# A change to a kernel

A Trainium2 kernel in raw Bass. Each change is traced through the code before it is run; then its result is given, and at the end why.

## The inputs

From the reference program:

~~~python
D_MODEL = 1024
BATCH = 1
SEQ = 256
DEPTH = 1
N_MEM = 256
HEAD_DIM = 64
FOX_HEADS = D_MODEL // HEAD_DIM
FOX_W = FOX_HEADS * HEAD_DIM
SB_HEADS = D_MODEL // HEAD_DIM
SB_W = SB_HEADS * HEAD_DIM
LRU_W = D_MODEL
LRU_BLOCKS = D_MODEL // HEAD_DIM
LRU_BW = LRU_W // LRU_BLOCKS
LRU_CONV = 4
LRU_C = 8.0
MEM_HEADS = 4
MEM_HD = D_MODEL // MEM_HEADS
MEM_W = MEM_HEADS * MEM_HD
N_BRANCH = 4
BRANCH_W = D_MODEL
D_FF = ((8 * D_MODEL // 3 + 255) // 256) * 256
FFN_CONV = 3
Q_BLOCK = 128
EPS = 1e-6
N_IN = 3 * FOX_W + FOX_HEADS + 2 * LRU_W + 3 * SB_W + MEM_W + N_BRANCH * D_MODEL
DEPTH_2 = 2
GRID_W = 64
CTX_LEN = 256
N_HEADS = 8
N_KV_HEADS = 2
HEAD_DIM_2 = 128
Q_PER_KV = N_HEADS // N_KV_HEADS
ROPE_THETA = 10000.0
GLA_HEADS = 4
GLA_DK = D_MODEL // 2 // GLA_HEADS
GLA_DV = D_MODEL // GLA_HEADS
GLA_RANK = 16
GLA_TAU = 16.0
GLA_CHUNK = 64
CONV_CH = D_MODEL
CONV_WIDTH = 31
D_FF_2 = -(-8 * D_MODEL // (3 * 256)) * 256
ALPHA = (2.0 * DEPTH_2) ** 0.25
def setup_inputs(seed=0):
    out = dict(first_inputs(seed))
    for name, value in second_inputs(seed + 1).items():
        if name != "x":
            out[name + "_2"] = value
    return out
def setup_inputs(seed=0):
    import zlib
    import numpy as np
    out = dict(_drawn_inputs(seed))
    spreads = {}
    factors = {'attn_norm_g': 6.676,
     'mem_norm_g': 8.0,
     'fox_q_norm_g': 8.0,
     'fox_k_norm_g': 8.0,
     'lru_conv_b': 5.65,
     'lru_b_a': 8.0,
     'lru_b_x': 8.0,
     'mem_q_norm_g': 8.0,
     'mem_k_norm_g': 8.0,
     'b_gate': 8.0,
     'ffn_norm_g': 4.93,
     'ffn_conv_b': 8.0,
     'ctx_2': 8.0,
     'c_ctx_2': 8.0,
     'b_ada_2': 6.706,
     'q_norm_2': 8.0,
     'k_norm_2': 8.0,
     'w_att_o_2': 7.4,
     'gla_w_a2_2': 8.0,
     'gla_b_a_2': 8.0,
     'gla_norm_2': 8.0,
     'conv_b_dw_2': 8.0,
     'conv_ln_g_2': 8.0,
     'conv_ln_b_2': 8.0}
    for name, (base, spread) in spreads.items():
        noise = np.random.default_rng([zlib.crc32(name.encode()), seed]).standard_normal(out[name].shape)
        drawn = base * np.exp(spread * noise) if base else spread * noise
        out[name] = jnp.asarray(drawn.astype(out[name].dtype))
    for name, factor in factors.items():
        out[name] = (out[name] * factor).astype(out[name].dtype)
    return out
~~~

## The kernel

This version passes the check below. Parts that the changes do not touch are left out, as marked.

~~~python
from contextlib import ExitStack
import numpy as np
import concourse.bass as bass
from concourse import mybir
F32 = mybir.dt.float32
BF16 = mybir.dt.bfloat16
U32 = mybir.dt.uint32
ALU = mybir.AluOpType
ACT = mybir.ActivationFunctionType
AX = mybir.AxisListType.X
P = 128
D = 1024
KC = D // P
S = 256
T2 = 2 * S
CTX = slice(0, S)
XS = slice(S, T2)
# ... lines 18 to 24 left out
SLOTS = 8
# ... lines 26 to 31 left out
CONV = 31
PAD = CONV // 2
ACT_SET_SIGMOID = 2
ACT_SET_LN_EXP = 6
WORKERS = 3
# ... lines 37 to 49 left out
ADA_AT, ADA_SLOT_OF, ADA_KEPT = ada_plan()
# ... lines 51 to 107 left out
    def sem(self, name):
        if name not in self.sems:
            self.sems[name] = self.ctx.enter_context(self.nc.semaphore(name))
        return self.sems[name]
class Step:
    def __init__(self, tally, plan, number, turn, counting=True):
        self.tally, self.plan, self.number, self.turn = tally, plan, number, turn
        self.counting = counting
        self.made = {}
        self.layer = plan[number][1]
        kind = plan[number][0]
        self.attends = not kind.endswith("_first")
        self.projects = not kind.endswith("_last")
        self.now = plan[number - 1][2] if kind.endswith("_last") else turn
        self.next = 0 if kind.endswith("_first") else turn + 1
    def start(self, name):
        counts = self.tally.counted.get(name, {})
        base = int(name in self.tally.primed) + sum(self.plan[p][2] * n for p, n in counts.items() if p < self.number)
        return self.turn * counts.get(self.number, 0) + base
    def unit(self, name):
        return 16 if name.startswith("loaded") else 1
    def done(self, name, k=0):
        return self.tally.sem(name), (self.start(name) + (k + 1)) * self.unit(name)
    def before(self, name, k=0):
        if self.number == min(self.tally.counted.get(name, {self.number: 0})):
            self.tally.seen.setdefault("primed", {})[name] = 1
        return self.tally.sem(name), (self.start(name) + k) * self.unit(name)
    def earlier(self, name, k):
        counts = self.tally.counted.get(name, {})
        n = int(name in self.tally.primed) + sum(self.plan[p][2] * n for p, n in counts.items() if p < self.number)
        return self.tally.sem(name), max(1, n - k)
    def so_far(self, name):
        return self.tally.sem(name), self.start(name) + self.made.get(name, 0)
    def tick(self, name):
        self.made[name] = self.made.get(name, 0) + 1
        if self.counting:
            row = self.tally.seen.setdefault(name, {})
            row[self.number] = row.get(self.number, 0) + 1
        return self.tally.sem(name), self.unit(name)
def program(nc, params, consts, stream, ada, cond, x_in, mem_in, ctx_in, out, counted):
    plan = phases()
    with ExitStack() as ctx:
        tally = Tally(nc, ctx, counted)
        def sb(name, *shape):
            return ctx.enter_context(nc.sbuf_tensor(name, [P, *shape], F32))
        X = sb("X", KC, T2)
        H = sb("H", KC, T2)
# ... lines 155 to 160 left out
        slots = sb("W", SLOTS, KC, P)
        W = [slots[:, u] for u in range(SLOTS)]
# ... lines 163 to 168 left out
        bank = [ctx.enter_context(nc.psum_tensor(f"bank{b}", [P, 512], F32)) for b in range(8)]
# ... lines 170 to 178 left out
        def work(at, *shape):
            n = int(np.prod(shape))
            v = WORK[:, at:at + n]
            if len(shape) == 2:
                v = v.rearrange("p (a b) -> p a b", a=shape[0])
            return v
# ... lines 185 to 204 left out
        def run(engine, bodies, prologue=None, ahead=(), heads=None):
            for number, (kind, layer, turns, _) in enumerate(plan):
                if number and (kind, layer) not in ahead:
                    engine.wait_ge(tally.sem("phase_done"), WORKERS * number)
# ... lines 209 to 229 left out
                engine.drain().then_inc(tally.sem("phase_done"), 1)
# ... lines 231 to 343 left out
        padded = work(0, 2, S + 2 * PAD)
        conv_sg = work(1024, T2)
        sg2 = work(1536, 2, T2)
        sg_conv = work(1024, KC, T2)
# ... lines 348 to 350 left out
        conv_w = [[v[:, i * 512:(i + 1) * 512].rearrange("p (c m) -> p c m", m=P) for i in range(4)]
# ... lines 352 to 401 left out
        EVEN, ODD = slice(0, KC, 2), slice(1, KC, 2)
# ... lines 403 to 412 left out
        d_sum = [[tails[r][:, at:at + (3 if q == 2 else 4) * P].rearrange("p (c m) -> p c m", m=P)
                  for q, (r, at) in enumerate(row)] for row in places]
# ... lines 415 to 420 left out
        h_sum = [MXF[:, i * 512:(i + 1) * 512].rearrange("p (c t) -> p c t", c=KC // 2) for i in range(4)]
        q_sum = [[v[:, i * D:(i + 1) * D].rearrange("p (j c m) -> p j c m", j=2, c=KC // 2) for i in range(4)]
                 for v in (SQF, WORK[:, 2048:6144])]
# ... lines 424 to 430 stand in the diff
                               for i in range(2))
        up_even, up_odd = ([v[:, at:at + T2].rearrange("p (j t) -> p j t", j=2) for v in (WORK[:, 0:2048], MXF[:, 2048:4096])]
# ... lines 433 to 442 left out
        def _(sp):
# ... lines 444 to 450 left out
            for number, (kind, layer, turns, widths) in enumerate(plan):
# ... lines 452 to 456 left out
                for u, w in enumerate(widths):
                    slot = (u + shift) % SLOTS
                    if last_use[slot]:
                        sp.wait_ge(tally.sem("unit"), last_use[slot])
                    sp.dma_start(W[slot][:, 0:w // P, :], stream[first + u, :, 0:w]
                                 .rearrange("p (c m) -> p c m", m=P)).then_inc(*s.tick(f"loaded{slot}"))
# ... lines 463 to 470 left out
                if turns > 1:
                    with sp.Fori(1, turns) as turn:
                        for u, w in enumerate(widths):
                            sp.wait_ge(tally.sem("unit"), turn * n + (first - n + u + 1))
                            sp.dma_start(W[u][:, 0:w // P, :], stream[turn * n + (first + u), :, 0:w]
                                         .rearrange("p (c m) -> p c m", m=P)).then_inc(tally.sem(f"loaded{u}"), 16)
# ... lines 477 to 483 left out
            sp.wait_ge(tally.sem("phase_done"), WORKERS * len(plan))
            sp.wait_ge(tally.sem("stored"), 16 * KC)
        @block.tensor
        def _(pe):
            follows = [("ln_ffn", 1), ("ln_mixer", 1)]
            waiting = [("ln_mixer", 0), ("post_ffn", 0), ("post_mixer", 1), ("post_ffn", 1)]
            def project(s, u, out_ap, cols, src=H, k=KC, first=True, last=True, tick=True):
                pe.wait_ge(*s.done(f"loaded{u}"))
                for c in range(k):
                    m = pe.matmul(out_ap, W[u][:, c, :], src[:, c, cols], start=first and c == 0,
                                  stop=last and c == k - 1)
                if tick:
                    m.then_inc(*s.tick("unit"))
                return m
# ... lines 498 to 626 left out
                    pe.wait_ge(tally.sem("phase_done"), WORKERS * s.number)
# ... lines 628 to 751 left out
                        product(acc[p][j], tile(t, 2 + j)[:, ODD, :], moved(t, j, 3)).then_inc(*s.tick("unit"))
# ... lines 753 to 778 left out
                pe.wait_ge(tally.sem("phase_done"), WORKERS * s.number)
# ... lines 780 to 823 left out
                pe.wait_ge(tally.sem("phase_done"), WORKERS * s.number)
# ... lines 825 to 848 left out
                        pe.wait_ge(tally.sem("phase_done"), WORKERS * s.number)
# ... lines 850 to 881 left out
                        m.then_inc(*s.tick("unit" if h else "out_tile"))
# ... lines 883 to 915 left out
                pe.wait_ge(tally.sem("phase_done"), WORKERS * s.number)
# ... lines 917 to 998 left out
                        product(acc[p][j], tile(t, 2 + j)[:, ODD, :], h_sum[3]).then_inc(*s.tick("unit"))
# ... lines 1000 to 1138 left out
                        pe.wait_ge(tally.sem("phase_done"), WORKERS * s.number)
# ... lines 1140 to 1200 left out
                        pe.wait_ge(tally.sem("phase_done"), WORKERS * s.number)
# ... lines 1202 to 1217 left out
                    pe.wait_ge(tally.sem("phase_done"), WORKERS * s.number)
# ... lines 1219 to 1456 left out
            def conv_halves():
# ... lines 1458 to 1462 left out
                def open_pair(s, j, begins=False):
                    acc, top, cross = (bank[5 - 3 * j + i][:, 0:P] for i in range(3))
                    a, sums = W[3 * j], conv_w[j]
                    pe.wait_ge(*s.before(f"acc_taken{j}"))
                    pe.wait_ge(*s.done(f"loaded{3 * j}"))
                    if begins:
                        pe.wait_ge(*s.earlier("state1", 0))
                    product(acc, a[:, EVEN, :], H[:, EVEN, left], first=True).then_inc(*s.tick(f"p1{j}"))
                    if begins:
                        pe.wait_ge(*s.earlier("scored", 0))
                        pe.wait_ge(*s.before(f"mixed{j}"))
                        project(s, 3 * j + 1, bank[j][:, 0:S], XS, src=Y2[j], tick=False)
                        pe.wait_ge(*s.earlier("r_taken", 0))
                        pe.wait_ge(*s.earlier("head_rstd", 0))
                    pe.wait_ge(*s.before(f"first_taken{j}"))
# ... lines 1478 to 1491 stand in the diff
                        if begins and c == 0:
                            m.then_inc(*s.tick("unit"))
                    m.then_inc(*s.tick(f"v3{j}"))
                def mix(s, j):
                    pe.wait_ge(*s.before(f"mixed{j}"))
                    project(s, 3 * j + 1, bank[j][:, 0:S], XS, src=Y2[j])
                def close_pair(s, j):
                    acc, cross = bank[5 - 3 * j][:, 0:P], bank[7 - 3 * j][:, 0:P]
                    pe.wait_ge(tally.sem("t_summed"), CONV_SUMS + 4)
                    pe.wait_ge(*s.done(f"v3_held{j}"))
# ... lines 1502 to 1513 stand in the diff
                    mix(following, 0)
                return lambda s: open_pair(s, 0, begins=True), middle, rest
            def conv_strassen():
# ... lines 1517 to 1521 left out
                def open_pair(s, j, begins=False):
                    acc, top, cross = (bank[5 - 3 * j + i][:, 0:S] for i in range(3))
                    a, sums = W[3 * j], conv_w[j]
                    pe.wait_ge(*s.before(f"acc_taken{j}"))
                    pe.wait_ge(*s.done(f"loaded{3 * j}"))
                    if begins:
                        pe.wait_ge(*s.earlier("state1", 0))
                    product(acc, a[:, EVEN, :], H[:, EVEN, CTX], first=True).then_inc(*s.tick(f"p1{j}"))
                    pe.wait_ge(*s.before(f"first_taken{j}"))
                    if begins:
                        pe.wait_ge(*s.earlier("r_taken", 1))
                    product(top, a[:, ODD, :], H[:, ODD, CTX], first=True).then_inc(*s.tick(f"p2{j}"))
                    if begins:
                        pe.wait_ge(*s.earlier("head_rstd", 0))
                        pe.wait_ge(*s.before(f"mixed{j}"))
                        project(s, 3 * j + 1, bank[j][:, :], slice(0, T2), src=Y2[j], tick=False)
                        pe.wait_ge(*s.earlier("r_taken", 0))
                    pe.wait_ge(tally.sem("t_summed"), 2)
                    pe.wait_ge(*s.done(f"p1_held{j}"))
                    pe.wait_ge(*s.done(f"w_summed{j}", 2))
                    product(acc, sums[1], conv_t[1]).then_inc(*s.tick(f"v2{j}"))
                    pe.wait_ge(*s.before(f"cross_taken{j}"))
                    pe.wait_ge(*s.done(f"w_summed{j}", 3))
# ... lines 1545 to 1552 left out
                    m.then_inc(*s.tick(f"v3{j}"))
# ... lines 1554 to 1556 left out
                def close_pair(s, j):
                    acc, cross = bank[5 - 3 * j][:, 0:S], bank[7 - 3 * j][:, 0:S]
                    pe.wait_ge(tally.sem("t_summed"), 4)
                    pe.wait_ge(*s.done(f"v3_held{j}"))
                    pe.wait_ge(*s.done(f"loaded{3 * j + 2}"))
                    product(acc, W[3 * j + 2][:, ODD, :], conv_t[3]).then_inc(*s.tick("unit"))
                    pe.wait_ge(*s.done(f"corner_taken{j}"))
                    product(cross, conv_w[j][3], H[:, ODD, XS]).then_inc(*s.tick(f"c12{j}"))
                def rest(s):
                    close_pair(s, 0)
                    open_pair(s, 1)
                    mix(s, 1)
                    close_pair(s, 1)
                def middle(s, following):
                    rest(s)
                    open_pair(following, 0)
                    mix(following, 0)
                return lambda s: open_pair(s, 0, begins=True), middle, rest
            def conv_norm_first(s):
                c0 = first_column(s.layer)
                n, cols = T2 - c0, slice(c0, T2)
                def gate(c):
                    project(s, c, bank[2 + (c + 3 + s.layer) % 6][:, 0:n], cols)
                one, two = (2, 3) if s.layer else (4, 5)
                for c in range(one):
                    if s.layer == 0:
                        pe.wait_ge(*s.earlier(("acc_taken0", "first_taken0", "cross_taken0", "acc_taken1")[c], 0))
                    gate(c)
                pe.wait_ge(tally.sem("phase_done"), WORKERS * s.number)
                pe.matmul(bank[0][:, 0:n], const("mean1024"), tile_sum[:, cols], start=True, stop=True).then_inc(*s.tick("mean"))
                for c in range(one, two):
                    gate(c)
                mean_pairs(s, bank[1][:, 0:n], cols)
# ... lines 1590 to 1593 left out
            run(pe, {"prepare": prepare, "fox": fox, "lru_in": lru_in,
# ... lines 1595 to 1597 left out
                     "gla": (gla_begin, gla_middle, gla_end), ("conv", 1): conv_halves(), "merge2": merge2, ("merge2", 0): merge_strassen,
                     "out2": out_tiles,
                     "post_mixer": layernorm, "ln_ffn": layernorm, ("up2", 0): up2, ("up2", 1): up_pairs, "down2": down_pairs, "post_ffn": layernorm, ("down2", 0): down_strassen,
                     ("conv", 0): conv_strassen(), "conv_norm": conv_norm_first, "mix_out": mix_out},
                ahead=[("conv", 0), ("conv", 1), ("fox_first", 0), ("fox", 0), ("fox_last", 0), ("lru_in", 0), ("stick_first", 0), ("stick", 0),
# ... lines 1603 to 1607 left out
        def _(act):
# ... lines 1609 to 1768 left out
            def merge1(s):
                def bias(t, odd):
                    return par("b_gate", t // 4 * KC + 2 * (t % 4) + odd)
                def hold(t, i, made, freed):
                    p = t % 2
                    act.wait_ge(*s.done(f"{made}0", t - 1))
                    act.wait_ge(*s.before(f"{freed}0", max(0, t - 2)))
                    act.activation(m_held[p][i], bank[4 + p][:, 0:S].rearrange("p (j t) -> p j t", j=2), ACT.Copy)\
                       .then_inc(*s.tick(f"{made}_held0"))
# ... lines 1778 to 1784 left out
                def odd_gate(t, side):
# ... lines 1786 to 1791 left out
                    src = m_corner[t % 2][:, 0, :] if side else bank[4 + t % 2][:, 0:P]
# ... lines 1793 to 1818 left out
            def up1(s):
                def hold(t, i, made, freed):
                    act.wait_ge(*s.done(f"{made}0", t - 1))
                    act.wait_ge(*s.before(f"{freed}0", max(0, t - 2)))
                    act.activation(up_held[t % 2][i], bank[4 + t % 2][:, 0:S].rearrange("p (j t) -> p j t", j=2), ACT.Copy)\
                       .then_inc(*s.tick(f"{made}_held0"))
# ... lines 1825 to 1835 left out
                def sigmoid(t, j):
                    act.wait_ge(*s.done(f"gate_conv{j}", t))
                    act.activation((up_even, up_odd)[j][t % 2][:, 0, :], (conv_even, conv_odd)[j][t % 2], ACT.Sigmoid)\
                       .then_inc(*s.tick(f"gate_sig{j}"))
# ... lines 1840 to 1863 left out
            def up_pairs(s):
# ... lines 1865 to 1867 left out
                def hold(t, i, made, freed):
                    act.wait_ge(*s.done(f"{made}0", t - 1))
                    act.wait_ge(*s.before(f"{freed}0", max(0, t - 2)))
                    act.activation(q_parts[t % 2][4 + i], bank[4 + t % 2][:, 0:S].rearrange("p (j t) -> p j t", j=2), ACT.Copy)\
                       .then_inc(*s.tick(f"{made}_held0"))
# ... lines 1873 to 1887 left out
            def down_pairs(s):
                def hold(p, i, made, freed):
                    act.wait_ge(*s.done(f"{made}0", p))
                    act.wait_ge(*s.before(f"{freed}0", max(0, p - 1)))
                    act.activation(half_held[p % 2][i], bank[p % 2][:, 0:P], ACT.Copy).then_inc(*s.tick(f"{made}_held0"))
# ... lines 1893 to 1899 left out
            def up2(s):
                n = (T2 - first_column(s.layer)) // 2
                def hold(j, i, made, freed):
                    act.wait_ge(*s.done(f"{made}{j}"))
                    act.wait_ge(*s.before(f"{freed}{j}"))
                    act.activation(held[j][:, i, 0:n], bank[3 * j][:, 0:n], ACT.Copy).then_inc(*s.tick(f"{made}_held{j}"))
# ... lines 1906 to 1925 left out
            def mix_out(s):
# ... lines 1927 to 1950 left out
                for j in range(2):
                    act.wait_ge(*s.done("unit", 8 + j))
                    act.activation(up_s[:, j, :], bank[2 + j][:, :], ACT.Sigmoid).then_inc(*s.tick(f"gate_sig{j}"))
            def layernorm(s, dest, scale, shift):
                c0 = norm_column(s.plan[s.number][0], s.layer)
                n = T2 - c0
                conv = s.plan[s.number][0] == "conv_norm"
# ... lines 1958 to 1968 left out
                if conv:
                    tables(ACT_SET_SIGMOID)
                for c in range(KC if conv else LATE):
# ... lines 1972 to 1975 left out
                                       bias=shift(c, part)).then_inc(*s.tick("affine"))
                    if conv:
                        act.wait_ge(*s.so_far("affine"))
                        act.activation(SQ[:, c, c0:T2], cen[:, c, c0:T2], ACT.Sigmoid).then_inc(*s.tick("conv_sig"))
                        act.wait_ge(*s.done("unit", c))
                        act.activation(sg_conv[:, c, 0:n], bank[2 + (c + 3 + s.layer) % 6][:, 0:n], ACT.Sigmoid)\
                           .then_inc(*s.tick("gate_conv"))
            def ln_mixer(s):
                layernorm(s, H, lambda c, part: MODS[s.layer][:, 8 + c, 1 - part:2 - part],
                          lambda c, part: MODS[s.layer][:, c, 1 - part:2 - part])
            def ln_ffn(s):
# ... lines 1987 to 1995 left out
            def attend(s):
                heads, units = attend_projections(s), attend_units(s.layer)
                normed = [f for f, head in enumerate(heads) if head != "v"]
                for stage, i, part, parts in attend_order(s):
                    if stage == "project" and part == parts - 1:
# ... lines 2001 to 2022 left out
            def gla(s):
# ... lines 2024 to 2071 left out
                for d, order in enumerate((orderf, orderb)):
# ... lines 2073 to 2084 left out
                rsqrt(s, eq[:, 0:n], gla_mean_bank[s.layer][:, 0:n], ek[:, 0:n], 1.0, "head_rstd")
            def conv_halves(s):
                def hold(j, made, to):
# ... lines 2088 to 2112 stand in the diff
                def sigmoid(ap, name, src=None, scale=1.0):
                    act.activation(ap, ap if src is None else src, ACT.Sigmoid, scale=scale).then_inc(*s.tick(name))
                for j, (held_two, c) in enumerate(((gate_held, gate_c), (glu_held, glu_c))):
                    act.wait_ge(*s.done(f"p1{j}"))
                    act.wait_ge(*s.before(f"corner_taken{j}"))
                    hold(j, "p1", held_two[:, 0, :])
                    act.wait_ge(*s.done(f"first_taken{j}"))
                    sigmoid(c[:, CTX], f"gate_sig{j}")
                    act.wait_ge(*s.done(f"v2{j}"))
                    act.wait_ge(*s.before(f"cross_taken{j}"))
                    hold(j, "v2", held_two[:, 1, :])
                    act.wait_ge(*s.done(f"v3{j}"))
                    hold(j, "v3", held_two[:, 0, :])
                    if j == 0:
                        act.wait_ge(*s.done("corner_taken0"))
                        sigmoid(gate_two[:, XS], "gate0", scale=-1.0)
                        act.wait_ge(*s.done("unit", 2))
                        act.wait_ge(*s.before("mixed1"))
                        sigmoid(gate_two[:, CTX], "acc_taken0", src=bank[5][:, 0:S], scale=-1.0)
                    act.wait_ge(*s.done(f"cross_taken{j}"))
                    sigmoid(c[:, XS], f"gate_sig{j}")
            def merge_strassen(s):
                def hold(p, name, n):
                    act.activation(merge_held[p % 2][:, n, :], bank[2 + 3 * (p % 2)][:, 0:S], ACT.Copy)\
                       .then_inc(*s.tick(f"{name}_held{p % 2}"))
                def first(p):
                    j, k = p % 2, p // 2
                    act.wait_ge(*s.done(f"p1{j}", k))
                    act.wait_ge(*s.before(f"corner_taken{j}", k))
                    hold(p, "p1", 0)
                def rest(p):
                    j, k = p % 2, p // 2
                    act.wait_ge(*s.done(f"v2{j}", k))
                    act.wait_ge(*s.before(f"cross_taken{j}", k))
                    hold(p, "v2", 1)
                    act.wait_ge(*s.done(f"v3{j}", k))
                    act.wait_ge(*s.done(f"first_taken{j}", k))
# ... lines 2150 to 2172 left out
        def _(dve):
# ... lines 2174 to 2366 left out
            def ada_tile(name, turn, k):
                first, loads, _, slot, count = ADA_AT[name]
# ... lines 2369 to 2377 left out
            def ada_keep(name, turn):
                first, _, kept, _, count = ADA_AT[name]
# ... lines 2380 to 2383 left out
            def merge1(s):
# ... lines 2385 to 2389 left out
                def sums(t):
                    made, n = "w_summed0", t - 1
                    a_even, _, b_even, b_odd = raw(t)
                    dve.tensor_tensor(m_sum[0], b_even, b_odd, ALU.add).then_inc(*s.tick(made))
                    dve.wait_ge(*s.done(made, 4 * n))
                    dve.tensor_tensor(m_sum[1], m_sum[0], a_even, ALU.add).then_inc(*s.tick(made))
                    dve.tensor_tensor(m_sum[2], a_even, b_even, ALU.add).then_inc(*s.tick(made))
# ... lines 2397 to 2431 left out
                        dve.tensor_tensor(g[:, 0:P], g[:, 0:P], bank[4 + p][:, P:S], ALU.mult).then_inc(*s.tick("acc_taken0"))
                        dve.wait_ge(*s.done("acc_taken0", t - 1))
                        dve.tensor_tensor(row[:, XS], row[:, XS], g, ALU.subtract).then_inc(*s.tick("mixed1"))
# ... lines 2435 to 2521 left out
                    dve.tensor_tensor(MX[:, b, CTX], MX[:, b, CTX], ctx, ALU.subtract).then_inc(*s.tick("mixed1"))
# ... lines 2523 to 2578 left out
                    dve.wait_ge(*s.done("unit" if h else "out_tile", i))
# ... lines 2580 to 2814 left out
                def sums(t):
                    p, k, n = t % 2, t // 2, t - 1
                    a, b, made = slots[:, 4 * p:4 * p + 2], slots[:, 4 * p + 2:4 * p + 4], "w_summed0"
                    for i in (2, 3, 0, 1):
                        dve.wait_ge(*s.done(f"loaded{4 * p + i}", k))
                    dve.wait_ge(*s.before("c120", max(0, n - 1)))
                    pair = [slots[:, 4 * p + 2 * i:4 * p + 2 * i + 2, rows, :] for i in range(2) for rows in (EVEN, ODD)]
                    a_even, a_odd, b_even, b_odd = pair
                    dve.tensor_tensor(q_sum[p][0], b_even, b_odd, ALU.add).then_inc(*s.tick(made))
                    dve.wait_ge(*s.done(made, 4 * n))
                    dve.tensor_tensor(q_sum[p][1], q_sum[p][0], a_even, ALU.add).then_inc(*s.tick(made))
                    dve.tensor_tensor(q_sum[p][2], a_even, b_even, ALU.add).then_inc(*s.tick(made))
                    dve.wait_ge(*s.done(made, 4 * n + 1))
                    dve.tensor_tensor(q_sum[p][3], q_sum[p][1], a_odd, ALU.add).then_inc(*s.tick(made))
# ... lines 2829 to 2896 left out
                def sums(p):
                    w, made = half_sum[p % 2], "w_summed0"
                    dve.wait_ge(*s.before("c120", max(0, p - 1)))
                    a, b = ([landed(p, which, q) for q in range(3)] for which in range(2))
                    for i, (one, two) in enumerate((((b, 0), (b, 1)), ((w[0], None), (a, 0)), ((a, 0), (b, 0)), ((w[1], None), (a, 1)))):
                        for q in range(3):
                            n = 3 if q == 2 else 4
                            x, y = (v[:, 4 * q:4 * q + n, :] if odd is None else v[q][:, odd:2 * n:2, :] for v, odd in (one, two))
                            o = dve.tensor_tensor(w[i][:, 4 * q:4 * q + n, :], x, y, ALU.add)
                        o.then_inc(*s.tick(made))
                        if i != 2:
                            dve.wait_ge(*s.done(made, 4 * p + i))
# ... lines 2909 to 3025 left out
            def layernorm(s):
# ... lines 3027 to 3029 left out
                src, cen = (Y2[2], Y2[2]) if kind == "conv_norm" else (X, H)
# ... lines 3031 to 3044 left out
                    dve.tensor_tensor(SQ[:, KC - 2, :], SQ[:, KC - 2, :], SQ[:, KC - 1, :], ALU.add).then_inc(*s.tick("paired"))
# ... lines 3046 to 3098 left out
            def gla(s):
# ... lines 3100 to 3198 left out
                                                 eq[:, 0:n], ALU.mult, ALU.mult)
                link(s, o)
                o = dve.tensor_tensor(Y2[1][:, bass.ds(s.turn * 2, 2), c0:T2], dist[:, :, 0:n], gr[:, :, 0:n], ALU.mult)
# ... lines 3202 to 3211 stand in the diff
                for tap in range(low, high):
                    src, w = padded[:, 1, tap:tap + S], par("conv_w1", s.turn + tap * KC)
                    if tap >= 2:
                        dve.wait_ge(s.so_far("dve")[0], s.so_far("dve")[1] - 1)
                    if tap == 0:
                        o = dve.tensor_scalar(sums[0], src, w, par("conv_b1", s.turn), ALU.mult, ALU.add)
                    elif tap == 1:
                        o = dve.tensor_scalar(sums[1], src, w, None, ALU.mult)
                    else:
                        o = dve.scalar_tensor_tensor(sums[tap % 2], src, w, sums[tap % 2], ALU.mult, ALU.add)
                    o.then_inc(*s.tick("dve"))
                if high == CONV:
# ... lines 3224 to 3253 stand in the diff
                dve.tensor_tensor(late_gate[:, far], late_gate_held[:, 1, :], bank[7][:, 0:P], ALU.add)\
                   .then_inc(*f.tick("cross_taken0"))
            def late_mix_att(f):
                dve.wait_ge(*f.done("unit", 1))
                dve.wait_ge(*f.done("gate_sig0", 1))
                dve.tensor_tensor(MX[:, f.turn, XS], late_gate[:, :], bank[0][:, 0:S], ALU.mult).then_inc(*f.tick("mixed0"))
            def late_mix_gla(f):
                dve.wait_ge(*f.done("unit", 4))
                dve.wait_ge(*f.done("acc_taken0"))
                dve.wait_ge(*f.done("gate0"))
                dve.tensor_tensor(late_two[:, :], late_two[:, :], bank[1][:, 0:S], ALU.mult).then_inc(*f.tick("mixed1"))
                dve.wait_ge(*f.done("mixed0"))
                dve.wait_ge(*f.done("mixed1", 0))
                dve.tensor_tensor(MX[:, f.turn, XS], MX[:, f.turn, XS], late_two[:, :], ALU.add).then_inc(*f.tick("mixed1"))
            def late_begin(f):
                for at in (0, PAD + S):
                    dve.memset(padded[:, 1, at:at + PAD], 0.0).then_inc(tally.sem("padding"), 1)
                late_sums(f, 0)
                sum_blocks(late_t, tally.sem("t_summed"), CONV_SUMS, sides=(left, right))
# ... lines 3273 to 3306 stand in the diff
                dve.wait_ge(*f.done(f"loaded{3 * j}"))
                dve.wait_ge(*f.done(f"loaded{3 * j + 2}"))
                dve.wait_ge(*f.before(f"c12{j}"))
                dve.tensor_tensor(sums[0], b[:, EVEN, :], b[:, ODD, :], ALU.add).then_inc(*f.tick(made))
                dve.tensor_tensor(sums[2], a[:, EVEN, :], b[:, EVEN, :], ALU.add).then_inc(*f.tick(made))
                dve.wait_ge(*f.done(made))
                dve.tensor_tensor(sums[1], sums[0], a[:, EVEN, :], ALU.add).then_inc(*f.tick(made))
                dve.wait_ge(*f.done(made, 2))
                dve.tensor_tensor(sums[3], sums[1], a[:, ODD, :], ALU.add).then_inc(*f.tick(made))
            def conv_taps(s, low, high):
                sums = [Y2[2][:, s.turn, :].rearrange("p (a t) -> p a t", t=S), work(2560, 2, S)]
                for tap in range(low, high):
                    src, w = padded[:, :, tap:tap + S], par("conv_w0", s.turn + tap * KC)
                    if tap >= 2:
                        dve.wait_ge(s.so_far("dve")[0], s.so_far("dve")[1] - 1)
                    if tap == 0:
                        o = dve.tensor_scalar(sums[0], src, w, par("conv_b0", s.turn), ALU.mult, ALU.add)
                    elif tap == 1:
# ... lines 3325 to 3333 left out
            def conv_glu_left(s):
                dve.wait_ge(*s.done("gate_sig1", 0))
                dve.wait_ge(*s.done("unit", 5))
                dve.scalar_tensor_tensor(padded[:, 0, PAD:PAD + S], glu_c[:, CTX], -1.0, bank[2][:, 0:S],
                                         ALU.mult, ALU.mult).then_inc(*s.tick("acc_taken1"))
            def conv_glu_right(s):
                dve.wait_ge(*s.done("c121"))
                dve.tensor_tensor(glu_c[:, XS], glu_held[:, 1, :], bank[4][:, 0:S], ALU.add)\
                   .then_inc(*s.tick("cross_taken1"))
                dve.wait_ge(*s.done("corner_taken1"))
                dve.wait_ge(*s.done("gate_sig1", 1))
                dve.scalar_tensor_tensor(padded[:, 1, PAD:PAD + S], glu_c[:, XS], -1.0, glu_corner[:, :],
                                         ALU.mult, ALU.mult).then_inc(*s.tick("glu"))
                dve.wait_ge(*s.done("acc_taken1"))
                dve.wait_ge(*s.done("glu"))
            def conv_first(f, j):
                dve.wait_ge(*f.done(f"p2{j}"))
                dve.wait_ge(*f.done(f"p1_held{j}"))
                dve.tensor_tensor((gate_c, glu_c)[j][:, CTX], (gate_held, glu_held)[j][:, 0, :], bank[6 - 3 * j][:, 0:S],
                                  ALU.add).then_inc(*f.tick(f"first_taken{j}"))
            def conv_corner(f, j):
                dve.wait_ge(*f.done("unit", 3 * j))
                dve.wait_ge(*f.done(f"v3_held{j}"))
                dve.tensor_tensor((gate_two[:, XS], glu_corner[:, :])[j], (gate_held, glu_held)[j][:, 0, :],
                                  bank[7 - 3 * j][:, 0:S], ALU.add).then_inc(*f.tick(f"corner_taken{j}"))
# ... lines 3359 to 3370 left out
                dve.tensor_tensor(gate_two[:, :], gate_two[:, :], bank[1][:, :], ALU.mult).then_inc(*f.tick("mixed1"))
                dve.wait_ge(*f.done("mixed0"))
                dve.wait_ge(*f.done("mixed1", 0))
                dve.tensor_tensor(MX[:, f.turn, :], MX[:, f.turn, :], gate_two[:, :], ALU.add).then_inc(*f.tick("mixed1"))
# ... lines 3375 to 3420 left out
        def _(pool):
# ... lines 3422 to 3424 left out
            pool.wait_ge(tally.sem("phase_done"), WORKERS * number["memory_first"])
            pool.dma_start(MX[:, :, CTX], cond).then_inc(tally.sem("cond_loaded"), 16)
            last = {}
            def load_ada(kind, layer, until, buffers):
                where = next(n for n, (k, l, _, _) in enumerate(plan) if (k, l) == (kind, layer))
                pool.wait_ge(tally.sem("phase_done"), WORKERS * where)
# ... lines 3431 to 3437 left out
            def pair_squares(layer):
                where = next(n for n, (kind, l, _, _) in enumerate(plan) if (kind, l) == ("conv_norm", layer))
                s, cols = Step(tally, plan, where, 0), slice(norm_column("conv_norm", layer), T2)
                for c in range(0, KC, 2):
# ... lines 3442 to 3460 stand in the diff
            load_ada("down1", 0, ("down1", "attend"), ada_w)
            load_ada("ln_mixer", 0, ("attend", "up2"), att_ada_w)
# ... lines 3463 to 3469 stand in the diff
    return np.asarray(v).reshape(-1, P).T
def unit(w, col, width=P):
    rows = w.shape[0]
# ... lines 3473 to 3475 left out
def weight_stream(a):
# ... lines 3477 to 3502 left out
    for l in range(LAYERS):
# ... lines 3504 to 3506 left out
        glu, gate = r + 1024, r + 1024 + 2048
# ... lines 3508 to 3594 left out
    cols = np.arange(T2)
# ... lines 3596 to 3606 left out
def kernel(**inputs):
# ... lines 3608 to 3620 left out
    _, counted = build({})
    _, counted = build(counted)
    nc, _ = build(counted)
# ... lines 3624 to 3626 left out
~~~

## The check

Each version is built for the chip and then run in the instruction-level simulator with its race detector on. The run must end, and the outputs must be finite and agree with the reference within bounds. A version can fail by a data race, a semaphore race, a deadlock, NaN or inf, wrong values, a read of memory that it has not written, or a refusal by the build. The simulator fills memory that was never written with NaN and refuses most reads of bytes that still belong to an earlier tile.

## Change 1, to the kernel above

~~~diff
--- before.py
+++ after.py
@@ -424,7 +424,6 @@
         q_parts = [[v[:, i * S:(i + 1) * S].rearrange("p (j t) -> p j t", j=2) for i in range(8)]
                    for v in (WORK[:, 0:2048], MXF[:, 2048:4096])]
         late_t = [SQF[:, i * 512:(i + 1) * 512].rearrange("p (c t) -> p c t", c=KC // 2) for i in range(4)]
-        late_glu, late_glu_held, late_glu_corner = work(576, S), work(1088, 2, P), work(1600, P)
         late_gate, late_gate_held, late_two = work(3072, S), work(1856, 2, P), work(3584, S)
         near, far = slice(0, P), slice(P, S)
         conv_even, conv_odd = ([YG[:, FT * T2 + (2 * i + p) * S:FT * T2 + (2 * i + p + 1) * S] for p in range(2)]
@@ -1478,14 +1477,13 @@
                     product(top, a[:, ODD, :], H[:, ODD, left], first=True).then_inc(*s.tick(f"p2{j}"))
                     pe.wait_ge(tally.sem("t_summed"), CONV_SUMS + 2)
                     pe.wait_ge(*s.done(f"p1_held{j}"))
-                    pe.wait_ge(*s.done(f"w_summed{j}", 0))
+                    pe.wait_ge(*s.done(f"w_summed{j}", 1))
                     product(acc, sums[1], late_t[1]).then_inc(*s.tick(f"v2{j}"))
                     pe.wait_ge(*s.before(f"cross_taken{j}"))
-                    pe.wait_ge(*s.done(f"w_summed{j}", 1))
-                    pe.wait_ge(*s.done("paired", 2 * j + 1))
                     product(cross, sums[0], late_t[0], first=True).then_inc(*s.tick("unit"))
                     pe.wait_ge(tally.sem("t_summed"), CONV_SUMS + 3)
                     pe.wait_ge(*s.done(f"v2_held{j}"))
+                    pe.wait_ge(*s.done(f"w_summed{j}", 2))
                     for c in range(KC // 2):
                         m = pe.matmul(acc, sums[2][:, c, :], late_t[2][:, c, :], start=False, stop=c == KC // 2 - 1,
                                       skip_group_check=True)
@@ -1502,12 +1500,14 @@
                     pe.wait_ge(*s.done(f"loaded{3 * j + 2}"))
                     product(acc, W[3 * j + 2][:, ODD, :], late_t[3]).then_inc(*s.tick("unit"))
                     pe.wait_ge(*s.done(f"corner_taken{j}"))
+                    pe.wait_ge(*s.done(f"w_summed{j}", 3))
                     product(cross, conv_w[j][3], H[:, ODD, right]).then_inc(*s.tick(f"c12{j}"))
                 def rest(s):
                     close_pair(s, 0)
-                    open_pair(s, 1)
+                    pe.wait_ge(*s.before("glu"))
+                    project(s, 3, bank[2][:, 0:S], XS)
                     mix(s, 1)
-                    close_pair(s, 1)
+                    project(s, 5, bank[3][:, 0:S], XS)
                 def middle(s, following):
                     rest(s)
                     open_pair(following, 0)
@@ -2088,25 +2088,26 @@
                     act.activation(to, bank[5 - 3 * j][:, 0:P], ACT.Copy).then_inc(*s.tick(f"{made}_held{j}"))
                 def sigmoid(ap, name, src=None, scale=1.0):
                     act.activation(ap, ap if src is None else src, ACT.Sigmoid, scale=scale).then_inc(*s.tick(name))
-                for j, (held_two, c) in enumerate(((late_gate_held, late_gate), (late_glu_held, late_glu))):
-                    act.wait_ge(*s.done(f"p1{j}"))
-                    act.wait_ge(*s.before(f"corner_taken{j}"))
-                    hold(j, "p1", held_two[:, 0, :])
-                    act.wait_ge(*s.done(f"first_taken{j}"))
-                    sigmoid(c[:, near], f"gate_sig{j}")
-                    act.wait_ge(*s.done(f"v2{j}"))
-                    act.wait_ge(*s.before(f"cross_taken{j}"))
-                    hold(j, "v2", held_two[:, 1, :])
-                    act.wait_ge(*s.done(f"v3{j}"))
-                    hold(j, "v3", held_two[:, 0, :])
-                    if j == 0:
-                        act.wait_ge(*s.done("corner_taken0"))
-                        sigmoid(late_two[:, far], "gate0", scale=-1.0)
-                        act.wait_ge(*s.done("unit", 2))
-                        act.wait_ge(*s.before("mixed1"))
-                        sigmoid(late_two[:, near], "acc_taken0", src=bank[5][:, 0:P], scale=-1.0)
-                    act.wait_ge(*s.done(f"cross_taken{j}"))
-                    sigmoid(c[:, far], f"gate_sig{j}")
+                act.wait_ge(*s.done("p10"))
+                act.wait_ge(*s.before("corner_taken0"))
+                hold(0, "p1", late_gate_held[:, 0, :])
+                act.wait_ge(*s.done("first_taken0"))
+                sigmoid(late_gate[:, near], "gate_sig0")
+                act.wait_ge(*s.done("v20"))
+                act.wait_ge(*s.before("cross_taken0"))
+                hold(0, "v2", late_gate_held[:, 1, :])
+                act.wait_ge(*s.done("v30"))
+                hold(0, "v3", late_gate_held[:, 0, :])
+                act.wait_ge(*s.done("corner_taken0"))
+                sigmoid(late_two[:, far], "gate0", scale=-1.0)
+                act.wait_ge(*s.done("unit", 2))
+                act.wait_ge(*s.before("mixed1"))
+                sigmoid(late_two[:, near], "acc_taken0", src=bank[5][:, 0:P], scale=-1.0)
+                act.wait_ge(*s.done("cross_taken0"))
+                sigmoid(late_gate[:, far], "gate_sig0")
+                act.wait_ge(*s.done("unit", 3))
+                act.wait_ge(*s.before("glu"))
+                sigmoid(conv_sg[:, 0:S], "glu_sig", src=bank[2][:, 0:S])
             def conv_strassen(s):
                 def hold(j, made, to):
                     act.activation(to, bank[5 - 3 * j][:, 0:S], ACT.Copy).then_inc(*s.tick(f"{made}_held{j}"))
@@ -3202,10 +3203,15 @@
                 o.then_inc(*s.tick("gla_end"))
             def late_sums(f, j):
                 a, sums, made = W[3 * j], conv_w[j], f"w_summed{j}"
+                b = W[3 * j + 2]
                 dve.wait_ge(*f.done(f"loaded{3 * j}"))
-                dve.wait_ge(*f.done("paired", 2 * j))
+                dve.wait_ge(*f.done(f"loaded{3 * j + 2}"))
+                dve.wait_ge(*f.before(f"c12{j}"))
+                dve.tensor_tensor(sums[0], b[:, EVEN, :], b[:, ODD, :], ALU.add).then_inc(*f.tick(made))
+                dve.wait_ge(*f.done(made, 0))
                 dve.tensor_tensor(sums[1], sums[0], a[:, EVEN, :], ALU.add).then_inc(*f.tick(made))
-                dve.wait_ge(*f.done(made, 0))
+                dve.tensor_tensor(sums[2], a[:, EVEN, :], b[:, EVEN, :], ALU.add).then_inc(*f.tick(made))
+                dve.wait_ge(*f.done(made, 1))
                 dve.tensor_tensor(sums[3], sums[1], a[:, ODD, :], ALU.add).then_inc(*f.tick(made))
             def late_taps(s, low, high):
                 sums = [Y2[2][:, s.turn, XS], work(2560, S)]
@@ -3224,30 +3230,21 @@
                     dve.wait_ge(*s.so_far("dve"))
                     link(s, dve.tensor_tensor(sums[0], sums[0], sums[1], ALU.add))
                     link(s, dve.tensor_tensor(tile_sum[:, XS], tile_sum[:, XS], sums[0], ALU.add))
-            def late_glu_left(s):
-                dve.wait_ge(*s.done("gate_sig1", 0))
+            def late_glu(s):
+                dve.wait_ge(*s.done("glu_sig"))
                 dve.wait_ge(*s.done("unit", 5))
-                dve.scalar_tensor_tensor(padded[:, 1, PAD:PAD + P], late_glu[:, near], -1.0, bank[2][:, 0:P],
-                                         ALU.mult, ALU.mult).then_inc(*s.tick("acc_taken1"))
-            def late_glu_right(s):
-                dve.wait_ge(*s.done("c121"))
-                dve.tensor_tensor(late_glu[:, far], late_glu_held[:, 1, :], bank[4][:, 0:P], ALU.add)\
-                   .then_inc(*s.tick("cross_taken1"))
-                dve.wait_ge(*s.done("corner_taken1"))
-                dve.wait_ge(*s.done("gate_sig1", 1))
-                dve.scalar_tensor_tensor(padded[:, 1, PAD + P:PAD + S], late_glu[:, far], -1.0, late_glu_corner[:, :],
-                                         ALU.mult, ALU.mult).then_inc(*s.tick("glu"))
-                dve.wait_ge(*s.done("acc_taken1"))
+                dve.tensor_tensor(padded[:, 1, PAD:PAD + S], conv_sg[:, 0:S], bank[3][:, 0:S], ALU.mult)\
+                   .then_inc(*s.tick("glu"))
                 dve.wait_ge(*s.done("glu"))
             def late_first(f, j):
                 dve.wait_ge(*f.done(f"p2{j}"))
                 dve.wait_ge(*f.done(f"p1_held{j}"))
-                dve.tensor_tensor((late_gate, late_glu)[j][:, near], (late_gate_held, late_glu_held)[j][:, 0, :],
+                dve.tensor_tensor(late_gate[:, near], late_gate_held[:, 0, :],
                                   bank[6 - 3 * j][:, 0:P], ALU.add).then_inc(*f.tick(f"first_taken{j}"))
             def late_corner(f, j):
                 dve.wait_ge(*f.done("unit", 3 * j))
                 dve.wait_ge(*f.done(f"v3_held{j}"))
-                dve.tensor_tensor((late_two[:, far], late_glu_corner[:, :])[j], (late_gate_held, late_glu_held)[j][:, 0, :],
+                dve.tensor_tensor(late_two[:, far], late_gate_held[:, 0, :],
                                   bank[7 - 3 * j][:, 0:P], ALU.add).then_inc(*f.tick(f"corner_taken{j}"))
             def late_gate_cross(f):
                 dve.wait_ge(*f.done("c120"))
@@ -3273,34 +3270,24 @@
                 dve.wait_ge(tally.sem("padding"), 4)
                 late_first(f, 0)
                 late_corner(f, 0)
-                late_sums(f, 1)
                 late_gate_cross(f)
                 late_mix_att(f)
-                late_first(f, 1)
-                late_corner(f, 1)
                 late_mix_gla(f)
             def late_middle(s, f):
-                late_glu_left(s)
                 late_sums(f, 0)
-                late_glu_right(s)
-                late_taps(s, 0, 3)
+                late_glu(s)
+                late_taps(s, 0, 4)
                 late_first(f, 0)
-                late_taps(s, 3, 11)
+                late_taps(s, 4, 13)
                 late_corner(f, 0)
-                late_sums(f, 1)
-                late_taps(s, 11, 21)
+                late_taps(s, 13, 20)
                 late_gate_cross(f)
-                late_taps(s, 21, 23)
+                late_taps(s, 20, 24)
                 late_mix_att(f)
-                late_taps(s, 23, 25)
-                late_first(f, 1)
-                late_taps(s, 25, 29)
-                late_corner(f, 1)
-                late_taps(s, 29, CONV)
+                late_taps(s, 24, CONV)
                 late_mix_gla(f)
             def late_end(s):
-                late_glu_left(s)
-                late_glu_right(s)
+                late_glu(s)
                 late_taps(s, 0, CONV)
             def conv_sums(f, j):
                 a, b, sums, made = W[3 * j], W[3 * j + 2], conv_w[j], f"w_summed{j}"
@@ -3442,19 +3429,6 @@
                     pool.wait_ge(*s.done("squared", c + 1))
                     pool.tensor_tensor(SQ[:, c, cols], SQ[:, c, cols], SQ[:, c + 1, cols], ALU.add)\
                         .then_inc(*s.tick("paired"))
-            def conv_weights():
-                where = next(n for n, (kind, l, _, _) in enumerate(plan) if (kind, l) == ("conv", 1))
-                pool.wait_ge(tally.sem("phase_done"), WORKERS * where)
-                def sums(f):
-                    for j in range(2):
-                        a, b, w = W[3 * j], W[3 * j + 2], conv_w[j]
-                        pool.wait_ge(*f.done(f"loaded{3 * j + 2}"))
-                        pool.wait_ge(*f.before(f"c12{j}"))
-                        pool.tensor_tensor(w[0], b[:, EVEN, :], b[:, ODD, :], ALU.add).then_inc(*f.tick("paired"))
-                        pool.wait_ge(*f.done(f"loaded{3 * j}"))
-                        pool.tensor_tensor(w[2], a[:, EVEN, :], b[:, EVEN, :], ALU.add).then_inc(*f.tick("paired"))
-                with pool.Fori(0, KC) as turn:
-                    sums(Step(tally, plan, where, turn))
             pool.wait_ge(tally.sem("ada_done"), 1)
             load_ada("merge1", 0, ("merge1", "out1"), cond_raw)
             load_ada("out1", 0, ("out1", "down1"), ada_w)
@@ -3463,7 +3437,6 @@
             pair_squares(0)
             load_ada("up2", 0, ("up2", "attend1"), ada_w)
             load_ada("ln_mixer", 1, ("attend1", None), att_ada_w)
-            conv_weights()
             pair_squares(1)
     return tally.seen
 def columns(v):
~~~

### Trace

1. The hunks in order.
   - The `late_glu*` work views are removed.
   - In PE `open_pair` (layer 1), the `w_summed` indices move. The waits on `w_summed` 1 and `paired` before `cross` go, and a wait on `w_summed` 2 comes after `cross`.
   - `close_pair` gains a wait on `w_summed` 3. `rest` swaps pair 1 for plain projections of slot 3 into bank 2 and slot 5 into bank 3, with `mix(s, 1)` between them.
   - ACT keeps pair 0 and adds `glu_sig`, a sigmoid from bank 2 into `conv_sg[:, 0:S]`.
   - DVE `late_sums` makes all four sums. `late_glu` replaces the left and right parts. `late_first` and `late_corner` keep gate views only. The tap ranges move.
   - Pool loses `conv_weights`.

2. Unit ticks per turn. Previously: cross 0, mix 1, close 2, cross 3, mix 4, close 5. Now: cross 0, mix 1, close 2, `project(s, 3)` 3, `mix(s, 1)` 4, `project(s, 5)` 5. That is six each way and one per slot. In the beginning turn the mix has `tick=False`, and the first v3 matmul supplies unit 1. `late_mix_gla` waits unit 4, and `late_glu` waits unit 5. The counts agree.

3. New `w_summed0` indices: `sums[0]` is 0, `sums[1]` is 1, `sums[2]` is 2 and `sums[3]` is 3. v2 reads `sums[1]` and waits index 1. Cross reads `sums[0]`, finished by then. v3 waits 2, and c12 waits 3. Each PE read of a sum is covered.

4. Is `conv_w[0]` overwritten too early? The next `late_sums` waits `f.before("c120")`, the previous turn's last product over these sums. PE products finish in order, so v2, cross and v3 are past. This closes at that wait.

5. Is slot `W[0]` released too early? SP reloads it with `sp.wait_ge(tally.sem("unit"), turn * n + (first - n + u + 1))`, which for u = 0 is met by the previous turn's unit tick 0. That tick sits on `product(cross, sums[0], late_t[0], first=True).then_inc(*s.tick("unit"))`.
   - DVE reads `a = W[0]` in `sums[1]`, in `sums[2]` (`a[:, EVEN, :]`) and in `sums[3]` (`a[:, ODD, :]`).
   - Before the tick, PE waits only on `t_summed`, `p1_held0`, `w_summed0` index 1 and the earlier `cross_taken0`. Index 1 marks the end of `sums[1]`.
   - `sums[2]` and `sums[3]` are issued after it. The wait on index 2 now comes after the cross product, and index 3 is waited only in `close_pair`.
   - The old text had `done(w_summed, 1)` (`sums[3]`) and `done("paired", 1)` (`sums[2]`) in front of the tick. Both are gone.

   So for turn 2 the SP load of `W[0]` may start when turn 1's cross is done, with nothing ordering it after DVE's `sums[3]` of turn 1. A middle turn, say 4 into 5, is the same. A DMA write and a DVE read of the same SBUF bytes are unordered. Slot 2 escapes: its tick, unit 2, follows the v3 wait on index 2, and `sums[3]` does not read `b`.

6. Deadlock in the steady turn? DVE `late_sums(f, 0)` waits `loaded0` and `loaded2` of f, which need units 0 to 2 of s, and c120 of s. PE reaches all of these in `close_pair(s, 0)`, whose `corner_taken0` came in the previous `late_middle`. Then `late_glu(s)` needs `glu_sig` (unit 3) and unit 5. `project(s, 3)` waits only the previous `glu`, and `mix(s, 1)` the previous `mixed1`. At taps 20, `late_gate_cross(f)` needs c120 of f, which PE issues in `rest(f)` with no wait on the remaining taps. No cycle appears.

7. `conv_sg[:, 0:S]` occupies work elements 1024 to 1280. `padded` ends at 572, `late_gate_held` starts at 1856 and the tap sum at 2560. The overwrite waits `before("glu")`, DVE's last read. The operands are legal: one PSUM input each, engines ACT and DVE.

8. Banks at the end of the phase. For layer 1, `conv_norm_first` calls `gate(0)` and `gate(1)` before its `phase_done` wait. They target `bank[2 + (c + 4) % 6]`, so banks 6 and 7. The explicit waits are under `if s.layer == 0`.
   - Bank 6: the last reader is `late_first`. `v3_held0` comes after ACT's `first_taken0` wait, and PE waits on it. Closed.
   - Bank 7: c120 of turn 7 is read by DVE in `late_gate_cross`, ticking `cross_taken0`. Formerly PE then waited `corner_taken1` of turn 7, which follows it on DVE. Now PE runs `project(s, 3)` (waits `glu` of turn 6), `mix(s, 1)` (`mixed1` of turn 6), `project(s, 5)`, `gate(0)`, `gate(1)`. DVE reaches `late_gate_cross(7)` only after tap 20 of turn 6, later than `glu` of turn 6. Nothing orders that read before `gate(1)`.

   This is a second unordered pair, in one PSUM bank. The Trainium skill's page "PSUM — Partial Sum Buffer" says that two engines on one bank and quadrant at once collide and that the chip does not arbitrate.

9. Sign of the GLU value. The sums `b_even + b_odd + a_even` and `a_even + b_even` are a Winograd form with `b` the negated second block. The old code agrees, multiplying by -1.0 in both halves. `weight_stream` is not in the diff, so slot 5 still holds negated weights, yet the new `late_glu` multiplies `conv_sg` by bank 3 with no -1.0. The packing lines themselves are left out, but the old scaling implies negation. Layer 1's GLU would come out with the wrong sign, a finite error seen only at the comparison.

10. Weighing. The slot 0 race exists in every turn after turn 0 that is followed by a reload, and the bank 7 race at the phase's end. The race detector meets both before the outputs are compared, so the sign error ranks after them. The forecast is a data race, first on `W[0]`.

Verdict before the run: it fails with a data race (chance of passing: 3 in 100).

### Result

The version failed with a data race.

~~~text
RaceCondition: Single-core race (core 0)
WRITE(W) without proper synchronization with prior op READ(W) which is DVE instruction #2910, but this WRITE is only synchronized with DVE instructions through #2909. The current op is SDMA packets on HWDGE queue of SP (qSPDynamicHW) engines 0,1,2,3,4,5,6,7,8,9,10,11,12,13,14,15 (#477 on engine 0).
Prior Instruction I-15865 : DVE TensorTensor out=[dt.float32@W_set+7168:[[8192, 128], [1, 512]]] in=[dt.float32@W_set:[[8192, 128], [256, 4], [1, 128]], dt.float32@W_set+2048:[[8192, 128], [256, 4], [1, 128]]] op=AluOpType.add  update:S[w_summed0]++1
Current Instruction I-1130 :  SP DMACopy out=[dt.float32@W_set:[[8192, 128], [1, 1024]], R64[SP_bcreg0_lo:SP_bcreg0_hi]] in=[dt.float32@stream_set:R[SP_tmp_1128][[1024, 128], [1, 1024]], R64[SP_bcreg0_lo:SP_bcreg0_hi]] queue=qSPDynamicHW mode=Copy oob_is_err=True cce_op=AluOpType.bypass single_packet=False ant_dge_precooked=True  update:S[loaded0]+=16
~~~

## Trying a fix

Step 5 found this race: DVE #2910 is `sums[2]`, reading `W[0]` and `W[2]` (offset 2048); #2909 is `sums[1]`, index 1. The slot 0 tick must follow `w_summed0` index 3. Steps 8 and 9 name two more faults, bank 7 and the lost -1.0, mended too.

~~~diff
--- before.py
+++ after.py
@@ -1481,4 +1481,5 @@
                     product(acc, sums[1], late_t[1]).then_inc(*s.tick(f"v2{j}"))
                     pe.wait_ge(*s.before(f"cross_taken{j}"))
+                    pe.wait_ge(*s.done(f"w_summed{j}", 3))
                     product(cross, sums[0], late_t[0], first=True).then_inc(*s.tick("unit"))
                     pe.wait_ge(tally.sem("t_summed"), CONV_SUMS + 3)
@@ -1582,4 +1583,6 @@
                     if s.layer == 0:
                         pe.wait_ge(*s.earlier(("acc_taken0", "first_taken0", "cross_taken0", "acc_taken1")[c], 0))
+                    elif c:
+                        pe.wait_ge(*s.earlier("cross_taken0", 0))
                     gate(c)
                 pe.wait_ge(tally.sem("phase_done"), WORKERS * s.number)
@@ -3234,5 +3237,5 @@
                 dve.wait_ge(*s.done("glu_sig"))
                 dve.wait_ge(*s.done("unit", 5))
-                dve.tensor_tensor(padded[:, 1, PAD:PAD + S], conv_sg[:, 0:S], bank[3][:, 0:S], ALU.mult)\
+                dve.scalar_tensor_tensor(padded[:, 1, PAD:PAD + S], conv_sg[:, 0:S], -1.0, bank[3][:, 0:S], ALU.mult, ALU.mult)\
                    .then_inc(*s.tick("glu"))
                 dve.wait_ge(*s.done("glu"))
~~~

Every DVE read of `W[0]` now precedes unit tick 0, and `gate(1)` follows the last read of bank 7. `late_sums` needs nothing from its own turn's cross product, so the earlier wait closes no cycle. The -1.0 restores the value's sign. Each slot keeps one unit tick. What remains is left-out text: another use of work elements 1024 to 1280, or DVE writing `conv_w[0]` too early now that Pool's wait at the phase's start is gone. Chance of passing: 74 in 100.

The patched version gave wrong values.

~~~text
output 0 (1, 256, 1024): relative error 3.015e-01 (under 2e-2 is asked for); farthest at (0, 28, 187): 2.3384346961975098 for -0.8266469836235046
~~~

### A second try, on top of the first

The run meets no race now, so the two added waits hold. The wrong values come from the first try's third edit, and its reading of the sign was wrong. The products match the Winograd form with A11, A12 the halves of `a` and A21, A22 the negated halves of `b`: `sums[2]` is `a` plus `b`, thus A11 - A21, and `sums[0]` is -(A21 + A22). So `acc` and the corner come out as minus `b` times H, and the old -1.0 undid a minus sign that the algorithm made, not one in the stream. `project(s, 5)` multiplies stored slot 5 by H directly, so bank 3 already has the right sign, and -1.0 flips the whole GLU. A repair must drop that factor at its one place; the change's own `tensor_tensor` line was correct.

~~~diff
--- before.py
+++ after.py
@@ -3237,5 +3237,5 @@
                 dve.wait_ge(*s.done("glu_sig"))
                 dve.wait_ge(*s.done("unit", 5))
-                dve.scalar_tensor_tensor(padded[:, 1, PAD:PAD + S], conv_sg[:, 0:S], -1.0, bank[3][:, 0:S], ALU.mult, ALU.mult)\
+                dve.tensor_tensor(padded[:, 1, PAD:PAD + S], conv_sg[:, 0:S], bank[3][:, 0:S], ALU.mult)\
                    .then_inc(*s.tick("glu"))
                 dve.wait_ge(*s.done("glu"))
~~~

Bank 3 holds slot 5 times H with the stored sign, and the sigmoid of slot 3 keeps scale 1, so the product equals what the pair gave after its -1.0. The waits for `W[0]` and bank 7 stay, and the last run ended without a race, a deadlock or NaN, which this edit cannot bring back. The small remaining risk is a second source of wrong values that the flipped GLU hid. Chance of passing: 95 in 100.

The patched version passed the check.

The last run confirms that the stored sign of slot 5 is right and that the outputs agree; the patched version was not run on a chip. The index 3 wait cures the `W[0]` race. It gives up the overlap of the cross product with `sums[2]` and `sums[3]`, and makes the later index 2 and 3 waits redundant. The bank 7 wait was never tested alone. In the first try, "the lost -1.0" was no fault: step 9's guess at left-out packing was taken over.

## Why change 1 failed

The rule, from code and message: where a reload waits only for a slot's release tick, that tick must follow all the slot's readers, not only those its own product needs. In the kernel before the change, `done(f"w_summed{j}", 1)` (its `sums[3]`) and `done("paired", 2 * j + 1)` (Pool's `sums[2]`) stood before that tick.

A chip has the same gap, since the Trainium skill's architecture page calls unsynchronised access a real hazard. Its DMA page gives about 0.6 µs to the first byte on this path and puts most of the roughly 2 µs fixed cost after the last byte, so the adds may or may not finish first. Whether the data would be damaged there is not known, since nothing was run on a chip.

The trace in hindsight. Step 5 decided it, and its main point holds: from turn 1 on, the tick was covered through index 1 only.

False: step 5, "waits only on": PE also awaits `acc_taken0`, `loaded0` and `first_taken0`. Step 6, "waits only the previous `glu`": `project` also awaits `loaded3`, and `mix(s, 1)` also awaits `loaded4`, which changes nothing there. Step 6, "PE reaches all of these in `close_pair(s, 0)`": units 0 and 1 of s come earlier, in the opening of pair 0 and its mix; only unit 2 and c120 are made in `close_pair`. The absence of a cycle stands. Step 8, "only after tap 20": `late_taps(s, 13, 20)` ends at tap 19. Step 9, "slot 5 still holds negated weights": the block matrix is A over minus B, with B plain, so the old -1.0 undid the sign of the algorithm. The first try believed step 9 and got wrong values; the patched version has the change's own product back and passes. Step 10's "sign error" falls with it.

Step 8's bank 7 race was shown by no run. It partly rests on left-out lines, and the patched version waits for `cross_taken0` before `gate(1)`, so its pass does not tell whether that wait was needed.

To carry over. When a change moves readers of a streamed slot to another engine, or moves or re-indexes the waits around its release tick, list every reader of the slot on every engine. Check that the reload is ordered after each of them, through the release tick or through another wait, and not only after those that feed the product carrying the tick.
